# A change to a kernel

A Trainium2 kernel in Tile. Each change is traced through the code before it is run; then its result is given, and at the end why.

## The inputs

From the reference program:

~~~python
D_MODEL = 1024
BATCH = 1
SEQ = 256
DEPTH = 1
GRID_W = 64
CTX_LEN = 256
RMS_EPS = 1e-6
D_MIX = 2 * D_MODEL
HEAD_DIM = 64
SSD_WIDTH = D_MIX // 2
SSD_HEADS = SSD_WIDTH // HEAD_DIM
SSD_GROUPS = 4
SSD_HPG = SSD_HEADS // SSD_GROUPS
SSD_STATE = 128
SSD_CONV = 5
SSD_CHUNK = 128
SSD_CONV_DIM = SSD_WIDTH + 2 * SSD_GROUPS * SSD_STATE
HY_WIDTH = D_MIX - SSD_WIDTH
HY_HEADS = HY_WIDTH // HEAD_DIM
HY_ORDER = 2
HY_SHORT = 3
HY_EMB = 33
HY_BANDS = (HY_EMB - 1) // 2
HY_HIDDEN = 64
HY_TARGET = 1e-2
HY_FAST_DECAY = 0.3
HY_SLOW_DECAY = 1.5
HY_MAX_DECAY = math.log(HY_TARGET) / HY_FAST_DECAY
HY_MIN_DECAY = math.log(HY_TARGET) / HY_SLOW_DECAY
PEER_HEADS = 8
PEER_KEYS = 128
PEER_EXPERTS = PEER_KEYS * PEER_KEYS
PEER_TOPK = 16
PEER_DKEY = 256
PEER_BLOCK = 128
OFF_XBC = SSD_WIDTH
OFF_DT = OFF_XBC + SSD_CONV_DIM
OFF_HY = OFF_DT + 2 * SSD_HEADS
D_IN_PROJ = OFF_HY + (HY_ORDER + 1) * HY_WIDTH
DEPTH_2 = 2
CHUNK = 64
D_MIX_2 = D_MODEL
A_HEADS = 6
A_HEAD_DIM = 64
def setup_inputs(seed=0):
    out = dict(first_inputs(seed))
    for name, value in second_inputs(seed + 1).items():
        if name != "x":
            out[name + "_2"] = value
    return out
def setup_inputs(seed=0):
    import zlib
    import numpy as np
    out = dict(_drawn_inputs(seed))
    spreads = {}
    factors = {'ssd_d': 3.331,
     'ssd_norm': 3.019,
     'a_w_up_2': 7.981,
     'a_ln_b_2': 3.832,
     'a_v_down_2': 4.089,
     'a_v_up_2': 4.314,
     'c_ln_g_2': 3.414,
     'c_ln_b_2': 12.549}
    for name, (base, spread) in spreads.items():
        noise = np.random.default_rng([zlib.crc32(name.encode()), seed]).standard_normal(out[name].shape)
        drawn = base * np.exp(spread * noise) if base else spread * noise
        out[name] = jnp.asarray(drawn.astype(out[name].dtype))
    for name, factor in factors.items():
        out[name] = (out[name] * factor).astype(out[name].dtype)
    return out
~~~

## The kernel

This version passes the check below. Parts that the changes do not touch are left out, as marked.

~~~python
from contextlib import ExitStack
import math
import numpy as np
import concourse.bass as bass
import concourse.tile as tile
from concourse import mybir
F32 = mybir.dt.float32
F32R = mybir.dt.float32r
U32 = mybir.dt.uint32
I32 = mybir.dt.int32
AF = mybir.ActivationFunctionType
ALU = mybir.AluOpType
AX = mybir.AxisListType
PSUM = bass.MemoryType.PSUM
P = 128
T = 256
D = 1024
# ... lines 18 to 26 left out
    def __init__(self):
        self.parts, self.at, self.n = [], {}, 0
    def add(self, name, a):
        a = np.asarray(a, np.float32)
        self.at[name] = (self.n, a.shape[1])
# ... lines 32 to 34 left out
        return np.ascontiguousarray(np.concatenate(self.parts, axis=1))
# ... lines 36 to 42 left out
    tri = [np.eye(P), s <= t, s < t, s >= t, s > t, np.ones((P, P)),
           np.broadcast_to(s % 32 == 0, (P, P)), (s // 64) == (t // 64)]
# ... lines 45 to 49 left out
    rows = lambda a: a.reshape(-1, P, a.shape[1]).transpose(1, 0, 2).reshape(P, -1)
# ... lines 51 to 103 left out
    left = set(range(len(gens)))
# ... lines 105 to 114 left out
def blend(main, side, n_main, n_side):
    done = 0
    for i, _ in enumerate(main):
        while done < (i + 1) * n_side // n_main:
            next(side, None)
            done += 1
    for _ in side:
        pass
class Halves:
    def __init__(self, parts):
        self.parts = parts
    def __getitem__(self, at):
        rows, cols = at
# ... lines 128 to 130 left out
class K:
    def __init__(self, ctx, tc, ins, pk_at, rw_at, dbg=None):
        self.ctx, self.tc, self.nc, self.ins = ctx, tc, tc.nc, ins
        self.pk_at, self.rw_at = pk_at, rw_at
        self.dbg = dbg
        self.more, self.turn_f, self.turn_h = None, 0, 0
        pool = lambda **k: ctx.enter_context(tc.tile_pool(**k))
        self.const = pool(name="const", bufs=1)
        self.stream = pool(name="stream", bufs=1)
        self.small = pool(name="small", bufs=1)
        self.dram = pool(name="dram", bufs=1, space=bass.MemoryType.DRAM)
        nc = self.nc
        npk = ins["pk"].shape[1]
        self.pk_t = self.const.tile([P, npk], F32, name="pk_t")
        nc.sync.dma_start(self.pk_t, ins["pk"])
        self.tri_t = self.const.tile([P, 8 * P], F32, name="tri")
        nc.sync.dma_start(self.tri_t, ins["k_tri"])
        self.rows = self.const.tile([P, D], F32, name="rows")
        self.gains = iter(("mix_norm_g.0", "ffn_norm_g.0", "mix_norm_g.1", "ffn_norm_g.1"))
        self.eps = self.const.tile([P, 1], F32, name="eps")
        nc.vector.memset(self.eps, 1e-6)
        self.mhalf = self.const.tile([P, 4], F32, name="mhalf")
        nc.vector.memset(self.mhalf, -0.5)
    def tri(self, name):
        i = TRI[name]
        return self.tri_t[:, i * P:(i + 1) * P]
# ... lines 157 to 159 left out
    def row(self, name, i=0, n=None, parts=P):
        o, w = self.rw_at[name]
        n = w if n is None else n
        return self.ins["rw"][0:1, o + i:o + i + n].to_broadcast([parts, n])
    def next_gain(self):
        n = next(self.gains, None)
        if n is not None:
            self.nc.sync.dma_start(self.rows, self.row(n))
    def show(self, name, ap):
        if self.dbg is not None and name in self.dbg:
            self.nc.sync.dma_start(self.dbg[name], ap)
    def split(self, src, wh, wl):
        nc = self.nc
        nc.scalar.copy(wh, src)
        nc.vector.tensor_tensor(wl, src, wh.bitcast(F32), ALU.subtract)
    def piece(self, n=1024, name="w"):
        pool, bufs, tag = self.stream, 4, "wf"
        if self.more is not None:
            i = self.turn_f % (4 + self.more[1])
            if i * 4 // (4 + self.more[1]) == (i + 1) * 4 // (4 + self.more[1]):
# ... lines 180 to 188 stand in the diff
            i = self.turn_h % m
            if i * 2 // m == (i + 1) * 2 // m:
                n, pool, bufs, tag = 1024, self.more[0], self.more[2], "2"
        self.turn_h += 1
        hs, ls = [], []
        for i in range(1024 // n):
            hs.append(pool.tile([P, n], F32R, name=name + "h", tag="wh" + tag, bufs=bufs))
# ... lines 196 to 201 stand in the diff
        nc.tensor.matmul(out, lh, rl, start=False, stop=False)
        nc.tensor.matmul(out, ll, rh, start=False, stop=stop)
    def rows_product(self, po, blocks, first, last):
        for tb in range(2):
            ts_ = slice(tb * P, (tb + 1) * P)
            for i, (ah, al, wh, wl) in enumerate(blocks):
                for nh in range(2):
                    ns = slice(nh * 512, (nh + 1) * 512)
                    self.mm3(po[tb * 2 + nh], ah[:, ts_], al[:, ts_], wh[:, ns], wl[:, ns], first and i == 0, last and i == len(blocks) - 1)
# ... lines 211 to 215 left out
    def rstd(self, pst, groups, n, heads=1, eps=1e-6, floor=None):
        nc = self.nc
        c, ng = groups[0][0].shape[0], len(groups)
        ones = self.tri("one")[:c, 0:1] if heads == 1 else self.tri("b64")[:, 0:P:64]
        m = ng * 2 * heads
        pss = pst([P, 4], "pss")
        for g, terms in enumerate(groups):
            for t in range(2):
                o = (g * 2 + t) * heads
                for i, v in enumerate(terms):
                    nc.tensor.matmul(pss[:, o:o + heads], v[:, t * P:(t + 1) * P], ones, start=i == 0, stop=i == len(terms) - 1)
# ... lines 227 to 238 left out
                    nc.tensor.matmul(out[h * w:(h + 1) * w, g, t * P:(t + 1) * P], r[:, o:o + 1].to_broadcast([P, w]), self.tri("id"),
                                     start=True, stop=True)
# ... lines 241 to 263 left out
def transpose_blocks(k, pst, src, nblk, evac):
    nc = k.nc
    for b0 in range(0, nblk, 4):
        pt = pst([P, 4, P], "pt")
        for j in range(4):
            nc.tensor.transpose(pt[:, j, :], src[:, (b0 + j) * P:(b0 + j + 1) * P], k.tri("id"))
# ... lines 270 to 289 left out
        self.k, self.x_t = k, x_t
        nc, ins = k.nc, k.ins
# ... lines 292 to 325 left out
    def pst(self, shape, name, tag="m"):
        return self.ps.tile(shape, F32, name=name, tag=tag, bufs=2)
# ... lines 328 to 354 left out
        def evac(b0, pt):
            v = pt.rearrange("p b (g s r) -> p b s g r", g=4, s=2)[:, :, :, :, 0]
            nc.vector.tensor_reduce(m, v, AX.X, ALU.add)
            nc.vector.tensor_tensor(m, m, k.pk("b_mod", nb * 4, 4)[:, :, None].to_broadcast([P, 4, 2]), ALU.add)
# ... lines 359 to 365 left out
        nc.tensor.matmul(pb, k.tri("sel"), mp, start=True, stop=True)
# ... lines 367 to 378 left out
            def evac(b0, pt, b=b):
                nc.vector.tensor_copy(xnT[:, b0:b0 + 4, b * P:(b + 1) * P], pt)
# ... lines 381 to 397 left out
    def project(self, blk, cols, tag="pj"):
        k = self.k
        out = self.pst([P, 512], "pv", tag)[:, :cols]
        wh, wl = k.load_split(k.ins["w_in"][blk])
# ... lines 402 to 416 left out
        k, nc, pst = self.k, self.k.nc, self.pst
# ... lines 418 to 432 left out
            nc.tensor.transpose(pd4[:, b, :], dtT[:, b * P:(b + 1) * P], k.tri("id")[:32, :32])
# ... lines 434 to 445 left out
        pr = pst([16, 2, T], "pr")
# ... lines 447 to 458 left out
        for i, (c, dr, terms) in enumerate(self.combos):
# ... lines 460 to 463 left out
        for i, (c, dr, _) in enumerate(self.combos[:6]):
            nc.vector.tensor_tensor(wst[:, i, :], wst[:, i, :], dt[:, c, dr * 16:dr * 16 + 16], ALU.mult)
    def t4(self, shape, name):
        return self.s.tile(shape, F32, name=name, tag="t4", bufs=3)
    def t2(self, shape, name):
        return self.s.tile(shape, F32, name=name, tag="t2", bufs=6)
    def t1(self, shape, name):
        return self.s.tile(shape, F32, name=name, tag="t1", bufs=4)
    def ahead(self, shape, name, size):
        return self.s.tile(shape, F32, name=name, tag="p%d" % size, bufs=2)
# ... lines 474 to 492 left out
        k, nc, pst, dt, wst = self.k, self.k.nc, self.pst, self.dt, self.wst
        BT, xsT, CT, sz = self.pre
        bt = self.t2([P, 4, P], "bt")
        pt = pst([P, 4, P], "pbt")
        for b in range(4):
            nc.tensor.transpose(pt[:, b, :], BT.rearrange("p j t -> p (j t)")[:, b * P:(b + 1) * P], k.tri("id"))
# ... lines 499 to 504 left out
                    nc.tensor.transpose(pt[:, j, i, :], xsT[:, i].rearrange("p j t -> p (j t)")[:, (b + j) * P:(b + j + 1) * P], k.tri("id"))
# ... lines 506 to 547 left out
                    nc.tensor.matmul(pR[:, j], k.tri("id")[:16, h0 + j:h0 + j + 1].to_broadcast([16, P]), self.csr[:, dr, :], start=True, stop=True)
# ... lines 549 to 582 left out
        k, nc, ins, pst = self.k, self.k.nc, self.k.ins, self.pst
# ... lines 584 to 599 left out
        for nh in range(2):
# ... lines 601 to 642 left out
        k, nc, pst, dft = self.k, self.k.nc, self.pst, self.dft
        uT = self.pre
        cs = slice(g * 256, g * 256 + 256)
# ... lines 646 to 651 left out
                    nc.tensor.transpose(pt[:, tb, i], z[:, i, tb::2], k.tri("id"))
# ... lines 653 to 702 left out
            oh = self.w.tile([P, T], F32R, name="oh", tag="oh", bufs=2)
# ... lines 704 to 709 left out
        nc, x_t = self.k.nc, self.x_t
# ... lines 711 to 713 left out
                mx = self.w.tile([P, 512], F32, name="mx", tag="mp", bufs=2)
# ... lines 715 to 726 left out
NPAIR = sum(n * m for _, n, m in RUNS)
class Carve:
    def __init__(self, big, first, last):
        self.v = big[:, first:last].rearrange("p e t -> p (e t)")
        self.o, self.have, self.turn = 0, {}, {}
    def tile(self, shape, dtype, name, n=2):
        size = 1
        for x in shape[1:]:
            size *= x
        i = self.turn.get(name, 0)
        self.turn[name] = (i + 1) % n
        if (name, i) not in self.have:
            assert self.o + size <= self.v.shape[1]
            self.have[name, i] = self.o
            self.o += size
        o = self.have[name, i]
        v = self.v[:, o:o + size]
        if dtype != F32:
            v = v.bitcast(dtype)
        dims = " ".join("abcde"[:len(shape) - 1])
        return v.rearrange("p (%s) -> p %s" % (dims, dims), **dict(zip("abcde", shape[1:]))) if len(shape) > 2 else v
class Phase2:
    def __init__(self, k, x_t, s2, b2, g2):
        self.k, self.x_t = k, x_t
        nc, ins, tc = k.nc, k.ins, k.tc
        with tc.tile_pool(name="p2ps", bufs=1, space=PSUM) as self.ps, tc.tile_pool(name="p2w", bufs=1) as self.w:
            self.A = self.w.tile([P, P, T], F32, name="A")
            self.g4 = self.w.tile([P, 16, 4, 16], F32, name="g4")
            self.xs = k.dram.tile([P, 2, D], F32, name="xs")
            self.G = k.dram.tile([16, P, 2048], F32, name="G")
            nc.sync.dma_start(self.xs, x_t)
            with tc.tile_pool(name="p2t", bufs=1) as self.t:
                self.fh = self.t.tile([P, 8, T], F32R, name="fh")
                self.fl = self.t.tile([P, 8, T], F32R, name="fl")
                self.iota = self.t.tile([P, P], F32, name="iota")
                nc.sync.dma_start(self.iota, ins["k_iota"])
                self.norm(x_t, s2, b2)
                side = chain(self.select(), self.gates())
                for e in range(P):
                    for _ in range(4):
                        next(side, None)
                    self.up(e)
                for _ in side:
                    pass
                nc.sync.dma_start(self.g4, self.gate_rows(0, 4))
            with tc.tile_pool(name="p2g", bufs=1) as self.t:
                self.down()
            self.finish(g2)
    def pst(self, shape, name, tag="m"):
        return self.ps.tile(shape, F32, name=name, tag=tag, bufs={"pj": 2, "m": 2, "acc": 4}[tag])
# ... lines 777 to 785 left out
            def evac(b0, pt, b=b):
                h = k.stream.tile([P, 4, P], F32, name="hm", tag="wf", bufs=4)
                for j in range(4):
                    d = b0 + j
                    nc.vector.tensor_scalar(h[:, j], pt[:, j], s2[:, d:d + 1], b2[:, d:d + 1], ALU.mult, ALU.add)
                at = slice(b0, b0 + 4), slice(b * P, (b + 1) * P)
                k.split(h, self.fh[:, *at], self.fl[:, *at])
# ... lines 793 to 795 left out
        wh, wl = k.load_split(src)
# ... lines 797 to 848 left out
                    hot = t.tile([P, 16, NPAIR], F32, name="hot")
# ... lines 850 to 866 left out
            top = t.tile([P, 8], F32, name="top")
# ... lines 868 to 872 left out
            s = t.tile([P, 8], F32, name="gs")
# ... lines 874 to 880 left out
                nc.tensor.transpose(pt[:, j], v.rearrange("p h k -> p (h k)"), k.tri("id"))
# ... lines 882 to 886 left out
        rest = self.temps.tile([P, n], F32, name="rest%d" % n)
# ... lines 888 to 894 left out
        pu = self.pst([P, 512], "pu", "pj")[:, :T]
        self.product(k.ins["u"][e], pu)
        nc.scalar.activation(self.A[:, e], pu, AF.Gelu)
    def gates(self):
        k, nc, t = self.k, self.k.nc, self.t
        places = Carve(self.A, 112, P)
        for t0 in range(0, T, 4):
# ... lines 902 to 913 left out
            pg = self.pst([P, 4, P], "pg", "acc")
# ... lines 915 to 924 left out
        self.po = [self.pst([P, 512], "po%d" % i, "acc") for i in range(4)]
# ... lines 926 to 943 left out
    def finish(self, g2):
        k, nc, x_t = self.k, self.k.nc, self.x_t
        for tb in range(2):
# ... lines 947 to 949 left out
            for nh in range(2):
                ns = slice(nh * 512, (nh + 1) * 512)
# ... lines 952 to 959 left out
            fn = k.stream.tile([P, D], F32, name="fn", tag="wf", bufs=4)
            nc.sync.dma_start(fn, k.row("final_norm"))
            nc.vector.scalar_tensor_tensor(x_t[:, tb], y, r, fn, ALU.mult, ALU.mult)
SQ = math.exp(-0.5)
NH = 6
def constants_second():
    i = np.arange(P)
    out = {}
    lev = []
    for j in range(7):
        n = 1 << j
        m = (i[:, None] // (2 * n) == i[None, :] // (2 * n)) & (i[None, :] // n % 2 == 1) & (i[:, None] // n % 2 == 0)
        lev.append(m.astype(np.float32))
    out["k_lev"] = np.concatenate([lev[0].T] + lev, axis=1)
    rot = np.zeros((P, 32), np.float32)
    for j in range(16):
        rot[64 + 16 + j, j] = -1.0
        rot[64 + j, 16 + j] = 1.0
    inv = np.zeros((P, 1), np.float32)
    f = (10000.0 ** (-np.arange(0, 32, 2, dtype=np.float64) / 32)).astype(np.float32)
    inv[64:80, 0] = f
    inv[80:96, 0] = f
    out["k_rope"] = np.concatenate([rot, inv], axis=1)
    q = np.arange(P)[:, None]
# ... lines 984 to 989 stand in the diff
    add = lambda n, a: pk.add("%s.%d" % (n, l), a)
    for n in ("shift_mu", "a_a0", "a_k_k", "a_k_a", "a_ln_g", "a_ln_b", "b_q_norm_g",
              "b_kv_norm_g", "b_out_g", "c_ln_g", "c_ln_b", "c_out_g"):
        add(n, _cols(g(n)))
    add("a_r_k", _cols(g("a_r_k").reshape(-1)))
    add("b_q_head_g", _pad(g("b_q_head_g")[:, None]))
# ... lines 996 to 1003 left out
def host_second(x):
    out = {"positions": x["positions_2"], "a_v_up": x["a_v_up_2"][0]}
    kr = lambda w: np.concatenate([np.zeros((D, 64), np.float32), w[:, 1664:1696], np.zeros((D, 32), np.float32)], axis=1)
    for l in range(2):
        w = x["w_in_2"][l]
        out["w_in2.%d" % l] = _blocks(np.concatenate([w[:, :1664], kr(w), w[:, 1696:]], axis=1)).reshape(18, P, 1024)
        out["w_out2.%d" % l] = x["w_out_2"][l]
        out["a_up.%d" % l] = np.concatenate([x[n + "_2"][l] for n in ("a_w_up", "a_a_up", "a_g_up")], axis=0)
        out["w_uq.%d" % l] = np.ascontiguousarray(x["b_w_uq_2"][l].reshape(2, P, 576).transpose(1, 0, 2)).reshape(P, 1152)
        out["w_ukv.%d" % l] = np.ascontiguousarray(x["b_w_ukv_2"][l].reshape(P, 6, 2, 64).transpose(0, 2, 1, 3)).reshape(P, 768)
# ... lines 1014 to 1022 left out
class Phase3:
    def __init__(self, k, x_t, l, shared):
        self.k, self.x_t, self.l, self.sh = k, x_t, l, shared
        nc, ins, tc = k.nc, k.ins, k.tc
        with tc.tile_pool(name="p3w%d" % l, bufs=1) as self.w:
            self.hh = self.w.tile([P, 8, T], F32R, name="hh")
            self.hl = self.w.tile([P, 8, T], F32R, name="hl")
            with tc.tile_pool(name="p3ps%d" % l, bufs=1, space=PSUM) as self.ps, tc.tile_pool(name="p3m%d" % l, bufs=1) as self.m:
                self.oT = self.w.tile([P, 8, T], F32, name="oT")
                self.norm()
                self.rwkv_pre()
                self.done = set()
                pairs = chain(self.rwkv_pair(0, 0), self.rwkv_pair(2, 0))
                weave((pairs, 1), (self.rwkv_pair(1, 1), 0.6), (chain(self.mla(), self.gmlp()), 0.8), (self.out_proj(), 0.4))
    def pst(self, shape, name, tag="m"):
        return self.ps.tile(shape, F32, name=name, tag="a" if tag == "m" else tag, bufs=2)
    def pk(self, name, i=0, n=1, parts=P):
        return self.k.pk("%s.%d" % (name, self.l), i, n, parts)
    def t(self, shape, name, tag=None):
        return self.m.tile(shape, F32, name=name, tag=tag or name, bufs=1)
    def norm(self, rows_out=None):
        k, nc, gain = self.k, self.k.nc, self.k.rows
        for b in range(2):
# ... lines 1046 to 1052 left out
            def evac(b0, pt, b=b):
                at = slice(b0, b0 + 4), slice(b * P, (b + 1) * P)
                k.split(pt, self.hh[:, *at], self.hl[:, *at])
# ... lines 1056 to 1059 left out
    def product(self, src):
        k = self.k
        out = self.pst([P, 512], "pv", "pj")[:, :T]
        wh, wl = k.load_split(src)
# ... lines 1064 to 1071 left out
    def sums(self, tag, terms, ones, name="pn"):
# ... lines 1073 to 1079 left out
        pst = lambda shape, name: self.pst(shape, name, "a")
# ... lines 1081 to 1109 left out
    def rwkv_pair(self, b, slot):
        k, nc, l, sh = self.k, self.k.nc, self.l, self.sh
        t = lambda shape, name: self.m.tile(shape, F32, name=name, tag="%s_%d" % (name, slot))
        pst = lambda shape, name: self.pst(shape, name, "r%d" % slot)
        sums = lambda terms, ones: self.sums("r%d" % slot, terms, ones)
        lev, up, lo = sh["lev"], self.up, self.lo
        cs = slice(b * P, (b + 1) * P)
# ... lines 1117 to 1123 left out
        pg = pst([P, T], "pg")
# ... lines 1125 to 1131 left out
        pr = k.rstd(pst, [[sq]], 1.0, heads=2, floor=1e-24)
# ... lines 1133 to 1172 left out
        X, XT = t([P, 4, P], "X"), t([P, 4, P], "XT")
# ... lines 1174 to 1218 left out
                    nc.tensor.transpose(pt[:, i], s, k.tri("id"))
# ... lines 1220 to 1270 left out
        pst = lambda shape, name: self.pst(shape, name, "a")
# ... lines 1272 to 1322 left out
        pst = lambda shape, name: self.pst(shape, name, "a")
# ... lines 1324 to 1337 left out
        pr = k.rstd(pst, [[sq[:, 0]], [sq[:, 1]]], 96.0)
# ... lines 1339 to 1341 left out
        pr = pst([P, 2, T], "prot")
# ... lines 1343 to 1350 left out
        mx, sm = t([P, 2], "mx"), t([P, 2], "sm")
# ... lines 1352 to 1369 left out
        pt = pst([P, 2, 2, P], "ptp")
        for qb in range(2):
            for kb in range(qb + 1):
                nc.tensor.transpose(pt[:, qb, kb], p[:, qb, kb * P:(kb + 1) * P], k.tri("id"))
# ... lines 1374 to 1376 left out
        po = pst([P, 2, P], "po")
# ... lines 1378 to 1385 left out
        pst = lambda shape, name: self.pst(shape, name, "a")
# ... lines 1387 to 1437 left out
    def out_proj(self):
# ... lines 1439 to 1443 left out
        for b in order:
            while b == 2 and "pair2" not in self.done:
                yield
            oh = self.w.tile([P, T], F32R, name="oh", tag="oh", bufs=2)
# ... lines 1448 to 1454 left out
        for tb in range(2):
            for nh in range(2):
                ns = slice(nh * 512, (nh + 1) * 512)
                nc.vector.tensor_tensor(x_t[:, tb, ns], x_t[:, tb, ns], po[tb * 2 + nh], ALU.add)
def shared_second(k, pool):
# ... lines 1460 to 1467 left out
    at = pool.tile([P, 2, T], F32, name="attn")
# ... lines 1469 to 1473 left out
    cs = pool.tile([P, T], F32, name="cos")
# ... lines 1475 to 1489 left out
NE = 8
class Dense(Phase3):
    def __init__(self, k, x_t, l):
        self.k, self.x_t, self.l = k, x_t, l
        nc, tc, ins = k.nc, k.tc, k.ins
        with tc.tile_pool(name="p4w", bufs=1) as self.w, tc.tile_pool(name="p4ps", bufs=1, space=PSUM) as self.ps:
# ... lines 1496 to 1498 left out
            k.more = (self.w, 8, 5)
            po = [self.ps.tile([P, 512], F32, name="po%d" % i) for i in range(4)]
            last, blocks = None, []
            for f in range(23):
                if f < 22:
                    g = self.w.tile([P, T], F32, name="g", tag="g", bufs=2)
                    nc.scalar.activation(g, self.product(ins["d_gate"][f]), AF.Silu)
# ... lines 1506 to 1508 left out
                    k.split(g, ah, al)
                if last:
                    blocks.append((*last, *k.load_split(ins["d_down"][f - 1])))
                    if f != 21:
                        k.rows_product(po, blocks, f == 1, f == 22)
                        blocks = []
                last = ah, al
            for tb in range(2):
                for nh in range(2):
                    ns = slice(nh * 512, (nh + 1) * 512)
                    nc.vector.tensor_tensor(x_t[:, tb, ns], x_t[:, tb, ns], po[tb * 2 + nh], ALU.add)
            k.more = None
# ... lines 1521 to 1643 stand in the diff
        for b in range(2):
            nc.tensor.transpose(pt[:, b * P:(b + 1) * P], hot[:, b].bitcast(F32), k.tri("id"))
        nc.scalar.copy(hotT, pt)
# ... lines 1647 to 1663 stand in the diff
        pt = self.pst([P, 4, P], "pta")
        for i in range(4):
            nc.tensor.transpose(pt[:, i], x["a"][:, i * P:(i + 1) * P], k.tri("id"))
# ... lines 1667 to 1696 stand in the diff
        k = K(ctx, tc, ins, pk_at, rw_at)
        x_t = k.const.tile([P, 2, D], F32, name="x_t")
        f = Phase1(k, x_t)
        Phase2(k, x_t, f.s2, f.b2, f.g2)
        with tc.tile_pool(name="second", bufs=1) as pool:
            shared = shared_second(k, pool)
# ... lines 1703 to 1710 stand in the diff
        pack_second(x, l, pk, rw)
    arrays = {**host_first(x), **host_peer(x), **host_second(x), **constants(), **constants_peer(), **constants_second(),
              "pk": pk.array(), "rw": rw.array()}
    return {n: np.ascontiguousarray(a) for n, a in arrays.items()}, pk.at, rw.at
def kernel(**inputs):
    import concourse.bacc as bacc
    from concourse.bass_utils import run_bass_kernel_spmd
    arrays, pk_at, rw_at = host_arrays({n: np.asarray(a) for n, a in inputs.items()})
    nc = bacc.Bacc("TRN2", target_bir_lowering=False, num_devices=1)
    ins = {n: nc.dram_tensor("in_%s_dram" % n.replace(".", "_"), a.shape, mybir.dt.from_np(a.dtype), kind="ExternalInput").ap()
           for n, a in arrays.items()}
    out = nc.dram_tensor("out_0_dram", (T, D), F32, kind="ExternalOutput").ap()
    with tile.TileContext(nc) as tc:
        program(tc, ins, out, pk_at, rw_at)
    r = run_bass_kernel_spmd(nc, [{"in_%s_dram" % n.replace(".", "_"): a for n, a in arrays.items()}], core_ids=[0])
    return r.results[0]["out_0_dram"].reshape(1, T, D)
~~~

## The check

Each version is built for the chip and then run in the instruction-level simulator with its race detector on. The run must end, and the outputs must be finite and agree with the reference within bounds. A version can fail by a data race, a semaphore race, a deadlock, NaN or inf, wrong values, a read of memory that it has not written, or a refusal by the build. The simulator fills memory that was never written with NaN and refuses most reads of bytes that still belong to an earlier tile. Tile gives a tile its slot at its first write; tiles of one tag take their slots in the order in which the code first writes them, while other ready work may be reordered; a deadlock over slots is found when the kernel is built.

## Change 1, to the kernel above

~~~diff
--- before.py
+++ after.py
@@ -180,9 +180,11 @@
                 pool, bufs, tag = self.more[0], self.more[1], "wf2"
         self.turn_f += 1
         return pool.tile([P, n], F32, name=name + "f", tag=tag, bufs=bufs)
-    def load_split(self, dram, name="w"):
+    def load(self, dram, name="w"):
         wf = self.piece(1024, name)
         self.nc.sync.dma_start(wf, dram)
+        return wf
+    def halves(self, wf, name="w"):
         n, pool, bufs, tag = 512, self.stream, 4, ""
         if self.more is not None:
             m = 2 + self.more[2]
@@ -196,6 +198,8 @@
             ls.append(pool.tile([P, n], F32R, name=name + "l", tag="wl" + tag, bufs=bufs))
             self.split(wf[:, i * n:(i + 1) * n], hs[i], ls[i])
         return Halves(hs), Halves(ls)
+    def load_split(self, dram, name="w"):
+        return self.halves(self.load(dram, name), name)
     def mm3(self, out, lh, ll, rh, rl, start, stop):
         nc = self.nc
         nc.tensor.matmul(out, lh, rh, start=start, stop=False)
@@ -984,6 +988,9 @@
     kk = np.arange(T)[None, :]
     m = [np.where(kk // 64 <= (b * P + q) // 64, 0.0, -1e30) for b in range(2)]
     out["k_attn"] = np.concatenate(m, axis=1).astype(np.float32)
+    j = np.arange(P)
+    rows = [j, j % 32] + [np.where(j // 32 % 2 == h, j % 32, -1) for h in range(2)]
+    out["k_rows"] = np.ascontiguousarray(np.broadcast_to(np.concatenate(rows).astype(np.float32), (P, 4 * P)))
     return out
 def pack_second(x, l, pk, rw):
     g = lambda n: x[n + "_2"][l]
@@ -1521,123 +1528,155 @@
     def pst(self, shape, name, tag="m"):
         return self.ps.tile(shape, F32, name=name, tag=tag, bufs=2)
 class Moe(Phase3):
-    def __init__(self, k, x_t, l):
+    ROWS = (128, 160, 128, 128, 128, 32, 32, 32)
+    def __init__(self, k, x_t, l, out):
         self.k, self.x_t, self.l = k, x_t, l
         nc, tc, ins = k.nc, k.tc, k.ins
         with tc.tile_pool(name="p5w", bufs=1) as self.w, tc.tile_pool(name="p5ps", bufs=1, space=PSUM) as self.ps:
             w = self.w
-            self.iota = w.tile([P, P], F32, name="iota")
-            nc.sync.dma_start(self.iota, ins["k_iota"])
+            self.iota = w.tile([P, 4, P], F32, name="iota")
+            nc.sync.dma_start(self.iota, ins["k_rows"].rearrange("p (n t) -> p n t", n=4))
             self.rh = w.tile([P, 2, D], F32R, name="rh")
             self.rl = w.tile([P, 2, D], F32R, name="rl")
             with tc.tile_pool(name="p5s", bufs=1) as more:
-                k.more = (more, 8, 5)
+                k.more = (more, 10, 4)
                 with tc.tile_pool(name="p5r", bufs=1) as r:
                     self.hh = r.tile([P, 8, T], F32R, name="hh")
                     self.hl = r.tile([P, 8, T], F32R, name="hl")
                     self.norm(lambda b, xn: k.split(xn, self.rh[:, b], self.rl[:, b]))
-                    self.route()
+                    self.route(r)
                 with tc.tile_pool(name="p5e", bufs=1) as self.e:
-                    self.rounds(range(NE), 2, self.pos)
-                    more = [nc.values_load(self.flag[0:1, e:e + 1], min_val=0, max_val=1) for e in range(NE)]
-                    for e in range(NE):
-                        with tc.If(more[e] > 0):
-                            self.second_round(e)
+                    store = lambda: nc.sync.dma_start(out.rearrange("(b p) d -> p b d", p=P), x_t)
+                    self.all_rows()
+                    store()
+                    over = nc.values_load(self.flag[0:1, NE:NE + 1], min_val=0, max_val=1)
+                    with tc.If(over > 0):
+                        each = [nc.values_load(self.flag[0:1, s:s + 1], min_val=0, max_val=1) for s in range(NE)]
+                        for s in range(NE):
+                            with tc.If(each[s] > 0):
+                                self.second_round(s)
+                        store()
                 k.more = None
     def pst(self, shape, name, tag="m"):
-        return self.ps.tile(shape, F32, name=name, tag=tag, bufs={"gu": 4, "m": 2, "dn": 2}[tag])
-    def route(self):
+        return self.ps.tile(shape, F32, name=name, tag=tag, bufs={"gu": 2, "dn": 2, "sg": 2, "m": 1, "x": 1}[tag])
+    def route(self, r):
         k, nc, w = self.k, self.k.nc, self.w
-        rf = w.tile([P, 8, NE], F32, name="rf")
+        rf = r.tile([P, 8, NE], F32, name="rf")
         nc.sync.dma_start(rf, k.ins["router"].rearrange("p (d e) -> p d e", d=8))
-        rH, rL = w.tile([P, 8, NE], F32R, name="rH"), w.tile([P, 8, NE], F32R, name="rL")
+        rH, rL = r.tile([P, 8, NE], F32R, name="rH"), r.tile([P, 8, NE], F32R, name="rL")
         k.split(rf, rH, rL)
-        self.sel = sel = w.tile([P, 2, NE], F32, name="sel")
-        self.gf = gf = w.tile([P, 2, NE], F32, name="gf")
+        io = self.iota[:, 0, :NE]
+        by = r.tile([P, 7, NE], F32, name="by")
         for b in range(2):
             pl = self.pst([P, NE], "pl")
             ts_ = slice(b * P, (b + 1) * P)
             for d in range(8):
                 k.mm3(pl, self.hh[:, d, ts_], self.hl[:, d, ts_], rH[:, d], rL[:, d], d == 0, d == 7)
-            lg = w.tile([P, NE], F32, name="lg", tag="lg", bufs=2)
+            lg = r.tile([P, NE], F32, name="lg", tag="lg", bufs=2)
             nc.vector.tensor_copy(lg, pl)
-            top = w.tile([P, 8], F32, name="top", tag="top", bufs=2)
-            ix = w.tile([P, 8], U32, name="ix", tag="ix", bufs=2)
-            ixf = w.tile([P, 8], F32, name="ixf", tag="ixf", bufs=2)
+            top = r.tile([P, 8], F32, name="top", tag="top", bufs=2)
+            ix = r.tile([P, 8], U32, name="ix", tag="ix", bufs=2)
+            ixf = r.tile([P, 8], F32, name="ixf", tag="ixf", bufs=2)
             nc.vector.max(top, lg)
             nc.vector.max_index(ix, top, lg)
             nc.vector.tensor_copy(ixf, ix)
-            g = w.tile([P, 2], F32, name="g2", tag="g2", bufs=2)
-            d = w.tile([P, 1], F32, name="gd", tag="gd", bufs=2)
+            g = r.tile([P, 2], F32, name="g2", tag="g2", bufs=2)
+            d = r.tile([P, 1], F32, name="gd", tag="gd", bufs=2)
             nc.vector.tensor_tensor(d, top[:, 1:2], top[:, 0:1], ALU.subtract)
             nc.scalar.activation(d, d, AF.Exp)
             nc.vector.tensor_scalar(g[:, 0:1], d, 1.0, None, ALU.add)
             nc.vector.reciprocal(g[:, 0:1], g[:, 0:1])
             nc.vector.tensor_tensor(g[:, 1:2], d, g[:, 0:1], ALU.mult)
-            io = self.iota[:, :NE]
-            oh = w.tile([P, 2, NE], F32, name="oh2", tag="oh2", bufs=2)
+            oh = r.tile([P, 2, NE], F32, name="oh2", tag="oh2", bufs=2)
             for i in range(2):
                 nc.vector.tensor_scalar(oh[:, i], io, ixf[:, i:i + 1], None, ALU.is_equal)
-            nc.vector.tensor_tensor(sel[:, b], oh[:, 0], oh[:, 1], ALU.add)
-            nc.vector.tensor_scalar(gf[:, b], oh[:, 0], g[:, 0:1], None, ALU.mult)
-            nc.vector.scalar_tensor_tensor(gf[:, b], oh[:, 1], g[:, 1:2], gf[:, b], ALU.mult, ALU.add)
+            nc.vector.tensor_tensor(by[:, 2 + b], oh[:, 0], oh[:, 1], ALU.add)
+            nc.vector.tensor_scalar(by[:, 4 + b], oh[:, 0], g[:, 0:1], None, ALU.mult)
+            nc.vector.scalar_tensor_tensor(by[:, 4 + b], oh[:, 1], g[:, 1:2], by[:, 4 + b], ALU.mult, ALU.add)
+        sel = by[:, 2:4]
         pp = self.pst([P, 3, NE], "pp")
         nc.tensor.matmul(pp[:, 0], k.tri("lt"), sel[:, 0], start=True, stop=True)
         nc.tensor.matmul(pp[:, 1], k.tri("one"), sel[:, 0], start=True, stop=False)
         nc.tensor.matmul(pp[:, 1], k.tri("lt"), sel[:, 1], start=False, stop=True)
         for b in range(2):
             nc.tensor.matmul(pp[:, 2], k.tri("one"), sel[:, b], start=b == 0, stop=b == 1)
-        self.pos = w.tile([P, 2, NE], F32, name="pos")
-        nc.vector.tensor_copy(self.pos, pp[:, :2])
-        self.flag = w.tile([P, NE], I32, name="flag")
-        nc.vector.tensor_scalar(self.flag, pp[:, 2], float(P), None, ALU.is_gt)
-    def one_hot(self, dst, e, b, pos):
-        self.k.nc.vector.tensor_scalar(dst, self.iota, pos[:, b, e:e + 1], self.sel[:, b, e:e + 1], ALU.is_equal, ALU.mult)
-    def gather(self, e0, n, pos):
+        nc.vector.tensor_copy(by[:, 0:2], pp[:, :2])
+        nc.vector.tensor_copy(by[:, 6], pp[:, 2])
+        key = r.tile([P, NE], F32, name="key")
+        nc.vector.scalar_tensor_tensor(key, by[:, 6], 8.0, io, ALU.mult, ALU.subtract)
+        nc.vector.tensor_scalar(key[:, 0:1], key[:, 0:1], 8192.0, None, ALU.add)
+        top = r.tile([P, 8], F32, name="ktop")
+        self.ix = ix = w.tile([P, 8], U32, name="kix")
+        ixf = r.tile([P, 8], F32, name="kixf")
+        nc.vector.max(top, key)
+        nc.vector.max_index(ix, top, key)
+        nc.vector.tensor_copy(ixf, ix)
+        oh = r.tile([P, NE, NE], F32, name="koh")
+        nc.vector.tensor_tensor(oh, io[:, None, :].to_broadcast([P, NE, NE]), ixf[:, :, None].to_broadcast([P, NE, NE]), ALU.is_equal)
+        pr = r.tile([P, 7, NE, NE], F32, name="kpr")
+        nc.vector.tensor_tensor(pr, oh[:, None].to_broadcast([P, 7, NE, NE]), by[:, :, None, :].to_broadcast([P, 7, NE, NE]), ALU.mult)
+        slots = w.tile([P, 7, NE], F32, name="slots")
+        nc.vector.tensor_reduce(slots, pr, AX.X, ALU.add)
+        self.pos, self.sel, self.gf = slots[:, 0:2], slots[:, 2:4], slots[:, 4:6]
+        self.flag = w.tile([P, NE + 1], I32, name="flag")
+        left = r.tile([P, NE + 1], F32, name="left")
+        for s, e in ((0, 1), (1, 2), (2, 5), (5, NE)):
+            nc.vector.tensor_scalar(left[:, s:e], slots[:, 6, s:e], float(self.ROWS[s]), None, ALU.is_gt)
+        nc.vector.tensor_reduce(left[:, NE:], left[:, :NE], AX.X, ALU.max)
+        nc.vector.tensor_copy(self.flag, left)
+        self.posx = w.tile([P, 2], F32, name="posx")
+        nc.vector.tensor_scalar(self.posx, self.pos[:, :, 1], -128.0, None, ALU.add)
+        self.index = [0] + [nc.values_load(ix[0:1, s:s + 1], engines=[mybir.EngineType.SP], min_val=0, max_val=NE - 1) for s in range(1, NE)]
+    def weights(self, name, s, *at):
+        i = self.index[s]
+        src = self.k.ins[name]
+        if isinstance(i, int):
+            return src[(i, *at)]
+        return src[(bass.ds(i, 1), *at)].rearrange("o p n -> (o p) n")
+    def place(self, s, b):
+        return (self.posx[:, b:b + 1], self.sel[:, b, 1:2]) if s < 0 else (self.pos[:, b, s:s + 1], self.sel[:, b, s:s + 1])
+    def one_hot(self, dst, kind, s, b, n=P):
+        pos, sel = self.place(s, b)
+        self.k.nc.vector.tensor_scalar(dst, self.iota[:, kind, :n], pos, sel, ALU.is_equal, ALU.mult)
+    def gather(self, hot, evac):
+        nc = self.k.nc
+        n = hot.shape[2]
+        for i, d0 in enumerate(range(0, 8, 4 // n)):
+            px = self.pst([P, 4 // n, n, P], "px", "mx"[i % 2])
+            for j in range(4 // n):
+                terms = [(src, b) for b in range(2) for src in (self.rh, self.rl)]
+                for t, (src, b) in enumerate(terms):
+                    nc.tensor.matmul(px[:, j].rearrange("p e s -> p (e s)"), src[:, b, (d0 + j) * P:(d0 + j + 1) * P],
+                                     hot[:, b].rearrange("p e s -> p (e s)"), start=t == 0, stop=t == 3)
+            evac(slice(d0, d0 + 4 // n), px)
+    def hots(self, n):
+        return self.e.tile([P, 2, 2, P], F32R, name="hot", tag="hot", bufs=1)[:, :, :n]
+    def gather_pair(self, s0):
+        k, e_ = self.k, self.e
+        hot = self.hots(2)
+        for b in range(2):
+            for i in range(2):
+                self.one_hot(hot[:, b, i], 0, s0 + i, b)
+        xh = e_.tile([P, 8, 2, P], F32R, name="xh", tag="xh", bufs=1)
+        xl = e_.tile([P, 8, 2, P], F32R, name="xl", tag="xl", bufs=1)
+        self.gather(hot, lambda at, px: k.split(px, xh[:, at], xl[:, at]))
+        return [self.unit(s0 + i, hot[:, :, i], xh[:, :, i], xl[:, :, i]) for i in range(2)]
+    def gather_third(self):
         k, nc, e_ = self.k, self.k.nc, self.e
-        hot = e_.tile([P, 2, n, P], F32R, name="hot", tag="hot", bufs=2)
+        hot = self.hots(2)
         for b in range(2):
-            for i in range(n):
-                self.one_hot(hot[:, b, i], e0 + i, b, pos)
-        xh = e_.tile([P, 8, n, P], F32R, name="xh", tag="xh", bufs=2)
-        xl = e_.tile([P, 8, n, P], F32R, name="xl", tag="xl", bufs=2)
-        for src, dst, eng in ((self.rh, xh, nc.scalar.copy), (self.rl, xl, nc.vector.tensor_copy)):
-            for d0 in range(0, 8, 4 // n):
-                px = self.pst([P, 4 // n, n, P], "px")
-                for j in range(4 // n):
-                    d = d0 + j
-                    for b in range(2):
-                        nc.tensor.matmul(px[:, j].rearrange("p e s -> p (e s)"), src[:, b, d * P:(d + 1) * P],
-                                         hot[:, b].rearrange("p e s -> p (e s)"), start=b == 0, stop=b == 1)
-                eng(dst[:, d0:d0 + 4 // n], px)
-        return hot, xh, xl
-    def second_round(self, e):
-        k, nc, e_ = self.k, self.k.nc, self.e
-        posk = e_.tile([P, 2, NE], F32, name="posk", tag="posk", bufs=2)
-        nc.vector.tensor_scalar(posk, self.pos, float(-P), None, ALU.add)
-        self.rounds([e], 1, posk)
-    def rounds(self, experts, n, pos):
-        last, rows = None, self.gather(experts[0], n, pos)
-        for i, e in enumerate(experts):
-            if i % n == 0 and i:
-                rows = after
-            x = self.expert(e, *(v[:, :, i % n] for v in rows))
-            for c in range(7):
-                pg = self.hidden("m_gate", x, c)
-                if last:
-                    self.turn(last)
-                pu = self.hidden("m_up", x, c)
-                a = self.e.tile([P, 512], F32, name="a", tag="a", bufs=2)
-                self.k.nc.scalar.activation(a, pg, AF.Silu)
-                self.k.nc.vector.tensor_tensor(a, a, pu, ALU.mult)
-                if last:
-                    self.out(last)
-                last = dict(x, a=a, c=c)
-                if c == 0 and i % n == n - 1 and i + 1 < len(experts):
-                    after = self.gather(e + 1, n, pos)
-        self.turn(last)
-        self.out(last)
-    def expert(self, e, hot, xh, xl):
+            for i, s in enumerate((-1, 5, 6, 7)):
+                self.one_hot(hot[:, b, 0, 32 * i:32 * i + 32], 0, s, b, 32)
+            self.one_hot(hot[:, b, 1], 0, 2, b)
+        self.z = e_.tile([P, 8, P], F32, name="xz")
+        xh = e_.tile([P, 8, P], F32R, name="xh1", tag="xh1", bufs=1)
+        xl = e_.tile([P, 8, P], F32R, name="xl1", tag="xl1", bufs=1)
+        def evac(at, px):
+            nc.scalar.copy(self.z[:, at], px[:, :, 0])
+            k.split(px[:, :, 1], xh[:, at], xl[:, at])
+        self.gather(hot, evac)
+        return self.unit(2, hot[:, :, 1], xh, xl)
+    def unit(self, s, hot, xh, xl):
         k, nc, e_ = self.k, self.k.nc, self.e
         hotT = e_.tile([P, T], F32R, name="hotT", tag="hotT", bufs=3)
         pt = self.pst([P, T], "pt")
@@ -1647,17 +1686,116 @@
         pgs = self.pst([P, NE], "pgs")
         for b in range(2):
             nc.tensor.matmul(pgs, hot[:, b].bitcast(F32), self.gf[:, b], start=b == 0, stop=b == 1)
-        gs = e_.tile([P, 1], F32, name="gs", tag="gs", bufs=3)
-        nc.vector.tensor_copy(gs, pgs[:, e:e + 1])
-        return dict(e=e, xh=xh, xl=xl, hotT=hotT, gs=gs)
-    def hidden(self, name, x, c):
-        k = self.k
+        gs = e_.tile([P, 1], F32, name="gs", tag="gs", bufs=4)
+        nc.vector.tensor_copy(gs, pgs[:, s:s + 1])
+        return dict(s=s, xh=xh, xl=xl, hotT=hotT, gs=gs)
+    def unit32(self, s):
+        k, nc, e_ = self.k, self.k.nc, self.e
+        hot = e_.tile([P, 2, 2, P], F32, name="hot32", tag="hot32", bufs=1)
+        hotT = e_.tile([P, 2, T], F32R, name="hotT32", tag="hotT32", bufs=2)
+        pt = self.pst([P, 2, T], "pt32")
+        for b in range(2):
+            for h in range(2):
+                self.one_hot(hot[:, b, h], 2 + h, s, b)
+                nc.tensor.transpose(pt[:, h, b * P:(b + 1) * P], hot[:, b, h], k.tri("id"))
+        nc.scalar.copy(hotT, pt)
+        pgs = self.pst([P, NE], "pgs32", "x")
+        for i in range(4):
+            nc.tensor.matmul(pgs, hot[:, i // 2, i % 2], self.gf[:, i // 2], start=i == 0, stop=i == 3)
+        gs = e_.tile([P, 1], F32, name="gs32", tag="gs32", bufs=2)
+        c = max(s, 0) or 1
+        nc.vector.tensor_copy(gs, pgs[:, c:c + 1])
+        return dict(s=s, hotT=hotT, gs=gs)
+    def scatter(self, x, y, rows):
+        k, nc, e_ = self.k, self.k.nc, self.e
+        nc.vector.tensor_scalar(y, y, x["gs"], None, ALU.mult)
+        yh = e_.tile([P, 512], F32R, name="yh", tag="yh", bufs=1)
+        yl = e_.tile([P, 512], F32R, name="yl", tag="yl", bufs=1)
+        k.split(y, yh, yl)
+        for i, (hotT, ns) in enumerate(rows):
+            for b in range(2):
+                po = self.pst([P, 512], "po", "mx"[b])
+                nc.tensor.matmul(po, hotT[:, b * P:(b + 1) * P], yh, start=True, stop=False)
+                nc.tensor.matmul(po, hotT[:, b * P:(b + 1) * P], yl, start=False, stop=True)
+                xo = self.x_t[:, b, ns]
+                nc.vector.tensor_tensor(xo, xo, po, ALU.add)
+    def all_rows(self):
+        units = self.gather_pair(0)
+        def slots():
+            nonlocal units
+            yield from self.big(units[0])
+            third = self.third
+            yield from self.big(units[1], self.unit32(-1))
+            pair = None
+            for i, _ in enumerate(self.big(third)):
+                if i == 8:
+                    pair = self.gather_pair(3)
+                yield
+            for x in pair:
+                yield from self.big(x)
+        def side():
+            for s in (5, 6, 7):
+                yield from self.small(s)
+        main, rest = slots(), side()
+        for _ in range(4):
+            next(main)
+        self.third = self.gather_third()
+        blend(main, rest, 5 * 21 - 6, 3 * 23)
+    def second_round(self, s):
+        k, nc, e_ = self.k, self.k.nc, self.e
+        keep = self.pos
+        pos = e_.tile([P, 2, NE], F32, name="posk", tag="posk", bufs=1)
+        nc.vector.tensor_scalar(pos, keep, float(-self.ROWS[s]), None, ALU.add)
+        self.pos = pos
+        hot = self.hots(1)
+        for b in range(2):
+            self.one_hot(hot[:, b, 0], 0, s, b)
+        xh = e_.tile([P, 8, P], F32R, name="xh1", tag="xh1", bufs=1)
+        xl = e_.tile([P, 8, P], F32R, name="xl1", tag="xl1", bufs=1)
+        self.gather(hot, lambda at, px: k.split(px[:, :, 0], xh[:, at], xl[:, at]))
+        for _ in self.big(self.unit(s, hot[:, :, 0], xh, xl)):
+            pass
+        self.pos = keep
+    def big(self, x, more=None):
+        nc, e_ = self.k.nc, self.e
+        last = None
+        for c in range(7):
+            px = self.pst([P, 2, P], "pwx", "x") if more else None
+            pg = self.hidden("m_gate", x, c, px and px[:, 0])
+            yield
+            if last:
+                self.turn(last)
+            pu = self.hidden("m_up", x, c, px and px[:, 1])
+            yield
+            a = e_.tile([P, 512], F32, name="a", tag="a", bufs=2)
+            nc.scalar.activation(a, pg, AF.Silu)
+            nc.vector.tensor_tensor(a, a, pu, ALU.mult)
+            ax = None
+            if more:
+                ax = e_.tile([P, P], F32, name="ax", tag="ax", bufs=1)
+                nc.scalar.activation(ax, px[:, 0], AF.Silu)
+                nc.vector.tensor_tensor(ax, ax, px[:, 1], ALU.mult)
+            if last:
+                self.out(last, more)
+                yield
+            last = dict(x, a=a, ax=ax, c=c)
+        self.turn(last)
+        self.out(last, more)
+        yield
+    def hidden(self, name, x, c, px):
+        k, nc = self.k, self.k.nc
         pw = self.pst([P, 512], "pw", "gu")
         for q in range(4):
-            wh, wl = k.load_split(k.ins[name][x["e"], c, q])
+            wf = k.load(self.weights(name, x["s"], c, q))
+            wh, wl = k.halves(wf)
             for i in range(2):
                 d, ns = 2 * q + i, slice(i * 512, (i + 1) * 512)
                 k.mm3(pw, x["xh"][:, d], x["xl"][:, d], wh[:, ns], wl[:, ns], d == 0, d == 7)
+            if px is not None:
+                for d in (2 * q, 2 * q + 1):
+                    for g in range(4):
+                        o = d % 2 * 512 + g * P
+                        nc.tensor.matmul(px[32 * g:32 * g + 32], self.z[:, d, 0:32], wf[:, o:o + P], start=d == 0, stop=d == 7)
         return pw
     def turn(self, x):
         k, nc, e_ = self.k, self.k.nc, self.e
@@ -1667,30 +1805,85 @@
         x["ah"] = e_.tile([P, 4, P], F32R, name="ah", tag="ah", bufs=2)
         x["al"] = e_.tile([P, 4, P], F32R, name="al", tag="al", bufs=2)
         k.split(pt, x["ah"], x["al"])
-    def out(self, x):
+        if x["ax"] is not None:
+            pt = self.pst([P, P], "ptx")
+            nc.tensor.transpose(pt, x["ax"], k.tri("id"))
+            x["aT"] = e_.tile([P, P], F32, name="axT", tag="axT", bufs=1)
+            nc.vector.tensor_copy(x["aT"], pt)
+    def out(self, x, more):
         k, nc, e_ = self.k, self.k.nc, self.e
-        if x["c"] == 0:
+        c = x["c"]
+        if c == 0:
             self.pd = [self.pst([P, 512], "pd%d" % i, "dn") for i in range(2)]
+        wfs = []
         for i in range(4):
-            f = 4 * x["c"] + i
-            wh, wl = k.load_split(k.ins["m_down"][x["e"], f])
+            f = 4 * c + i
+            wfs.append(k.load(self.weights("m_down", x["s"], f)))
+            wh, wl = k.halves(wfs[i])
             for nh in range(2):
                 ns = slice(nh * 512, (nh + 1) * 512)
                 k.mm3(self.pd[nh], x["ah"][:, i], x["al"][:, i], wh[:, ns], wl[:, ns], f == 0, f == 27)
-        if x["c"] < 6:
+        if more:
+            pd = self.pst([P, 512], "pdx", "x")
+            self.down32(pd, wfs, [x["aT"][:, 32 * i:32 * i + 32] for i in range(4)], True, True)
+            if c == 0:
+                more["y"] = e_.tile([P, 512], F32, name="yx")
+                nc.vector.tensor_copy(more["y"], pd)
+            else:
+                nc.vector.tensor_tensor(more["y"], more["y"], pd, ALU.add)
+        if c < 6:
             return
         for nh in range(2):
             y = e_.tile([P, 512], F32, name="y", tag="y", bufs=1)
-            nc.vector.tensor_scalar(y, self.pd[nh], x["gs"], None, ALU.mult)
-            yh = e_.tile([P, 512], F32R, name="yh", tag="yh", bufs=2)
-            yl = e_.tile([P, 512], F32R, name="yl", tag="yl", bufs=2)
-            k.split(y, yh, yl)
-            for b in range(2):
-                po = self.pst([P, 512], "po")
-                nc.tensor.matmul(po, x["hotT"][:, b * P:(b + 1) * P], yh, start=True, stop=False)
-                nc.tensor.matmul(po, x["hotT"][:, b * P:(b + 1) * P], yl, start=False, stop=True)
-                xo = self.x_t[:, b, nh * 512:(nh + 1) * 512]
-                nc.vector.tensor_tensor(xo, xo, po, ALU.add)
+            nc.scalar.copy(y, self.pd[nh])
+            self.scatter(x, y, [(x["hotT"], slice(nh * 512, (nh + 1) * 512))])
+        if more:
+            self.scatter32(more)
+    def down32(self, pd, wfs, rows, first, last):
+        nc = self.k.nc
+        for i in (0, 2):
+            for j in range(2):
+                for nh in range(2):
+                    o = 64 * j + 32 * nh
+                    nc.tensor.matmul(pd[o:o + 32], rows[i + j], wfs[i + j][:, nh * 512:(nh + 1) * 512], start=first and i == 0, stop=last and i == 2)
+    def scatter32(self, x):
+        self.scatter(x, x["y"], [(x["hotT"][:, nh], slice(nh * 512, (nh + 1) * 512)) for nh in range(2)])
+    def small(self, s):
+        k, nc, e_ = self.k, self.k.nc, self.e
+        x = self.unit32(s)
+        cols = slice(32 * (s - 4), 32 * (s - 4) + 32)
+        for h in range(2):
+            cs = range(4 * h, min(4 * h + 4, 7))
+            n = 32 * len(cs)
+            ps = []
+            for name in ("m_gate", "m_up"):
+                ps.append(self.pst([P, 512], "ps", "sg"))
+                for q in range(4):
+                    wfs = [k.load(self.weights(name, s, c, q)) for c in cs]
+                    for i in range(2):
+                        d = 2 * q + i
+                        for g, wf in enumerate(wfs):
+                            nc.tensor.matmul(ps[-1][32 * g:32 * g + 32], self.z[:, d, cols], wf[:, i * 512:(i + 1) * 512], start=d == 0, stop=d == 7)
+                    yield
+            a = e_.tile([P, 512], F32, name="as", tag="as", bufs=1)
+            nc.scalar.activation(a[:n], ps[0][:n], AF.Silu)
+            nc.vector.tensor_tensor(a[:n], a[:n], ps[1][:n], ALU.mult)
+            pt = self.pst([P, 4, P], "pts")
+            for i in range(4):
+                nc.tensor.transpose(pt[:, i, :n], a[:n, i * P:(i + 1) * P], k.tri("id")[:n, :n])
+            aT = e_.tile([P, 4, P], F32, name="asT", tag="asT", bufs=1)
+            nc.scalar.copy(aT[:, :, :n], pt[:, :, :n])
+            pd = self.pst([P, 512], "pds", "sg")
+            for g, c in enumerate(cs):
+                wfs = [k.load(self.weights("m_down", s, 4 * c + i)) for i in range(4)]
+                self.down32(pd, wfs, [aT[:, i, 32 * g:32 * g + 32] for i in range(4)], g == 0, c == cs[-1])
+                yield
+            if h == 0:
+                x["y"] = e_.tile([P, 512], F32, name="ys", tag="ys", bufs=1)
+                nc.vector.tensor_copy(x["y"], pd)
+            else:
+                nc.vector.tensor_tensor(x["y"], x["y"], pd, ALU.add)
+        self.scatter32(x)
 def program(tc, ins, out, pk_at, rw_at):
     nc = tc.nc
     with ExitStack() as ctx:
@@ -1703,8 +1896,7 @@
             Phase3(k, x_t, 0, shared)
             Dense(k, x_t, 0)
             Phase3(k, x_t, 1, shared)
-        Moe(k, x_t, 1)
-        nc.sync.dma_start(out.rearrange("(b p) d -> p b d", p=P), x_t)
+        Moe(k, x_t, 1, out)
 def host_arrays(x):
     pk, rw = pack_first(x)
     for l in range(2):
~~~

### Trace

1. The diff, hunk by hunk.
 - `load_split` becomes `load` plus `halves`, with the same tags.
 - `constants_second` adds `k_rows`: four maps of 128 columns, the last two holding -1 in masked columns.
 - `Moe.__init__` widens `iota` to [P,4,P], sets `k.more` to (more, 10, 4), stores inside the class and puts the guarded overflow path under an outer guard.
 - `pst` now has tags gu 2, dn 2, sg 2, m 1, x 1.
 - `route` sorts experts into slots and loads `index` registers on SP.
 - `gather*`, `unit` and `unit32` touch `hot`, `xh`, `xh1`, `xz`, `hot32`, `hotT32` (bufs 2), and PSUM m and x.
 - `scatter` uses `po` in "mx"[b].
 - `all_rows` blends `slots()` with `side()`.
 - `big`, `hidden`, `turn` and `out` add `px` and `pdx` (tag x), `ax` (bufs 1) and `ptx` (tag m).
 - `down32` and `small` add 32-row outputs in tag sg.
 - `program` passes `out`.

2. PSUM space. 2+2+2+1+1 = 8 tiles. The largest shapes, `[P, 512]`, `[P, 4, P]` and `[P, 2, T]` in fp32, are 2 KiB each, so exactly eight banks. It fits.

3. 32-row matmuls: `nc.tensor.matmul(pd[o:o + 32], ...)` with o = 0, 32, 64, 96. These are legal column tiles. Could one group's `start` clear another's bits? The Trainium skill's PSUM page says the zero region is the bank times the quadrants written, so the four quadrants are independent. In `pwx`, the gate half ends with `stop=d == 7` before the up half starts in the same quadrants; clearing bits leaves its data alone. Closed.

4. Names and first writes. `self.third` is assigned after four `next(main)`, and read only after `big(units[0])` ends at yield 21. `self.z` is written in `gather_third`, before the blend and so before `small(5)`. `pts` and `aT` are written and read over `:n` alike (n = 128, then 96). `hot` in `gather_third` is filled by four 32-column pieces plus `hot[:, b, 1]`. Each read has its writer.

5. Yield counts. `big`: c=0 gives yields 1, 2; c=1..6 give gate, up, out (3c, 3c+1, 3c+2); one final, total 21. `small`: h=0 gives 8+4, h=1 gives 8+3, total 23. The blend runs with n_main = 99 and n_side = 69, after four main yields have already been taken.

6. When does the side cross from slot 5 to slot 6? The 24th `next(side)` runs the tail of `small(5)`, that is `self.scatter32(x)`, then `unit32(6)`. It needs (i+1)*69//99 >= 24: at i+1=34 the value is 23, at i+1=35 it is 24. Main is then at yield 35+4 = 39, and 39-21 = 18 inside `big(units[1], self.unit32(-1))`. Yield 18 is c=6 right after the gate.

7. State there. `px` of c=6 (tag x, one slot) has had its gate half written. Still to come in code are `turn(last)` for c=5, the up half, `nc.scalar.activation(ax, px[:, 0], AF.Silu)` and the multiply. The side now asks for tag x: `po = self.pst([P, 512], "po", "mx"[b])` with b=1. Its first write must await the release of px(6). Does that alone jam? No: the up matmuls are independent of the side's `po` and may be scheduled first. The question is whether px(6)'s last readers depend on it.

8. `ax` has bufs=1, so the activation that writes ax(6) needs ax(5) released. The last reader of ax(5) is `nc.tensor.transpose(pt, x["ax"], k.tri("id"))` in `turn` for c=5, which the code reaches after the side's step 24. That transpose writes `ptx`, tag m, one slot, behind every tile of tag m the side has just asked for: the two `po` with b=0, then `pt32` of `unit32(6)`.

9. Can `pt32(6)` be released? Its reader is `nc.scalar.copy(hotT, pt)` into `hotT32`, bufs=2. The order of those tiles is unit32(5) (side step 1, at i=1, within units[0]), unit32(-1) (at the start of units[1]), unit32(6). The third needs one of the first two freed. unit32(-1) is read by `scatter32(more)` at the end of this `big`, further on. unit32(5) is read by every `po` matmul in `scatter32(5)`, the b=1 ones included, and those sit in tag x behind px(6).

10. The ring: px(6) release → ax(6) write → ax(5) release by `ptx` → tag m release by `pt32(6)` → hotT32 slot from unit32(5) → `po` b=1 in tag x → px(6) release. Is any link softened by reordering? Tags x and m have one slot each and are first written in code order; ax has one; hotT32's other holder waits for later work of the same `big`. Freeing unit32(-1) instead needs `self.out(last, more)` of c=6, which needs ax(6). No link opens.

11. Would an earlier point jam first? `small(5)` asks for m and sg only between its own `unit32` (units[0], with no px live) and its scatter, so no x request meets a live px before step 24. This ring is the first one traced.

12. Remaining places. `posx` is pos-128, so a selected token at position 127 in slot 1 gives -1, and equals the -1 filler of kinds 2 and 3 in `unit32(-1)`. That would corrupt `gs` and `hotT` whenever slot 1 holds at least 128 tokens: wrong values depending on the data. Slots 5 to 7 keep pos >= 0 and are safe. `store()` inside `tc.If` rewrites the same DRAM bytes; Tile tracks that access. The `K.piece` lines for the "wf2" condition are partly left out; nothing rests on them.

13. Weighing. The slot ring follows from constant loop counts, independent of data or timing, and a deadlock over slots is found at build, before any number is computed. The -1 filler comes second and depends on routing. The forecast is that the version should fail with a deadlock over the tag x, `ax`, tag m and `hotT32` slots.

Verdict before the run: it deadlocks (chance of passing: 12 in 100).

### Result

The version deadlocked.

~~~text
DeadlockException: Deadlock detected!
Tile hot32_27711 (needed by I-27714, InstTensorScalarPtr from kernel.py::1640) is waiting for a slot of tag 'hot32' (without tag= or offset=, a tile's tag is its name) of pool 'p5e' (bufs=1); all of that tag's slots are held by hot32_25173.
Tile po_25161 (needed by I-25162, InstMatmult from kernel.py::1718) is waiting for a slot of tag 'x' of pool 'p5ps' (bufs=1); all of that tag's slots are held by pwx_25065.
Tile hotT32_25174 (needed by I-25184, InstTensorCopy from kernel.py::1701) is waiting for a slot of tag 'hotT32' (without tag= or offset=, a tile's tag is its name) of pool 'p5e' (bufs=2); all of that tag's slots are held by hotT32_22292, hotT32_23408.
Tile pta_25209 (needed by I-25210, InstMatmult from kernel.py::1804) is waiting for a slot of tag 'm' of pool 'p5ps' (bufs=1); all of that tag's slots are held by pt32_25175.
Tile ax_25326 (needed by I-25327, InstActivation from kernel.py::1776) is waiting for a slot of tag 'ax' (without tag= or offset=, a tile's tag is its name) of pool 'p5e' (bufs=1); all of that tag's slots are held by ax_24996.
Tile wh_25434 (needed by I-25436, InstTensorCopy from kernel.py::173) is waiting for a slot of tag 'wh' (without tag= or offset=, a tile's tag is its name) of pool 'stream' (bufs=4); all of that tag's slots are held by wh_25331, wh_25335, wh_25371, wh_25375.
Tile wh_25450 (needed by I-25452, InstTensorCopy from kernel.py::173) is waiting for a slot of tag 'wh2' of pool 'p5s' (bufs=4); all of that tag's slots are held by wh_25347, wh_25359, wh_25410, wh_25422.
Tile wf_25594 (needed by I-25595, InstDMACopy from kernel.py::185) is waiting for a slot of tag 'wf' (without tag= or offset=, a tile's tag is its name) of pool 'stream' (bufs=4); all of that tag's slots are held by wf_25329, wf_25408, wf_25448, wf_25566.
If the tiles on a line above must be live at the same time, raise bufs= for their tag or give some of them another tag.
[cut]
~~~

## Trying a fix

Step 10 found it: po_25161 waits for pwx_25065 in `x`, ax_25326 for ax_24996, pta_25209 for pt32_25175, hotT32_25174 for hotT32_22292. The blended side must ask for no `x` slot, wherever it crosses. The patch also removes the -1 filler of step 12.

~~~diff
--- before.py
+++ after.py
@@ -990,5 +990,5 @@
     out["k_attn"] = np.concatenate(m, axis=1).astype(np.float32)
     j = np.arange(P)
-    rows = [j, j % 32] + [np.where(j // 32 % 2 == h, j % 32, -1) for h in range(2)]
+    rows = [j, j % 32] + [np.where(j // 32 % 2 == h, j % 32, -256) for h in range(2)]
     out["k_rows"] = np.ascontiguousarray(np.broadcast_to(np.concatenate(rows).astype(np.float32), (P, 4 * P)))
     return out
@@ -1700,5 +1700,5 @@
                 nc.tensor.transpose(pt[:, h, b * P:(b + 1) * P], hot[:, b, h], k.tri("id"))
         nc.scalar.copy(hotT, pt)
-        pgs = self.pst([P, NE], "pgs32", "x")
+        pgs = self.pst([P, NE], "pgs32")
         for i in range(4):
             nc.tensor.matmul(pgs, hot[:, i // 2, i % 2], self.gf[:, i // 2], start=i == 0, stop=i == 3)
@@ -1715,5 +1715,5 @@
         for i, (hotT, ns) in enumerate(rows):
             for b in range(2):
-                po = self.pst([P, 512], "po", "mx"[b])
+                po = self.pst([P, 512], "po")
                 nc.tensor.matmul(po, hotT[:, b * P:(b + 1) * P], yh, start=True, stop=False)
                 nc.tensor.matmul(po, hotT[:, b * P:(b + 1) * P], yl, start=False, stop=True)
~~~

With `po` and `pgs32` in tag `m`, the side never queues behind a live `pwx`. Every `m` tile is written and read between two yields, so code order always leaves its one slot free. PSUM stays at eight banks. The filler -256 lies below the least `posx`, -128. The remaining risk is a value or race fault in the overflow path or the 32-row units, which the build error hid; passing looks likelier than not. Chance of passing: 77 in 100.

The patched version passed the check.

The run confirms that the ring is gone and that no other fault fails the check; the patched version was not run on a chip. The patch cures the fault. It also takes the alternation of `po` over two banks from the main stream's `scatter`, which needed no change for this ring. `gather` keeps "mx"[i % 2], and no `pwx` is live there. The try's "must ask for no `x` slot, wherever it crosses" is stricter than the rule: the side may ask for `x` where no live tile holds it, as `unit32(5)` did for `pgs32` within `units[0]` in the failing version. Neither the `pgs32` move nor the filler was tested alone.

## Why change 1 failed

The rule is the one stated under the check: tiles of one tag are first written in code order. So one-slot tags are safe when code order never asks for a tag, one-slot or not, while earlier tiles that still have uses to come hold all of its slots. Reordering may rescue such a request, but here the ring closed.

Before the change `Moe` had no second stream: `rounds` was plain code, no PSUM tile tag there had fewer than two slots, and neither `pwx` nor `ax` existed.

On a chip. The build stops while the instructions are being ordered, so no program exists and nothing reaches a chip.

The trace in hindsight. Steps 6 to 10 decided it. The recount holds: 34·69//99 = 23, 35·69//99 = 24, and 35 + 4 − 21 = 18. Step 8 leaves out one queue member: `pta` stands in tag `m` between `pt32` and `ptx`.

Step 12 is false where it says that the `K.piece` lines for the "wf2" condition are "partly left out": the condition and the assignment are printed. Nothing rested on it.

The other fault of step 12, position 127 − 128 = −1 meeting the −1 filler, was in the failing code and is absent from the patched version, which fills with −256, below the least `posx` of −128. The build stopped first, so its effect was not run.

To carry over. When two generators are blended and share a tag, find each interleave point at which live tiles hold all of its slots while code order asks for another, and follow what their last uses wait for, through the other tags, back to the new request.
